# A change to a kernel

A Trainium2 kernel in Tile. Each change is traced through the code before it is run; then its result is given, and at the end why.

## The inputs

From the reference program:

~~~python
D_MODEL = 1024
BATCH = 1
SEQ = 512
DEPTH = 2
HEAD_DIM = 64
SB_HEADS = 8
SB_WIDTH = SB_HEADS * HEAD_DIM
NSA_HEADS = 8
NSA_KV_HEADS = 2
NSA_GROUP = NSA_HEADS // NSA_KV_HEADS
NSA_WIDTH = NSA_HEADS * HEAD_DIM
NSA_KV_WIDTH = NSA_KV_HEADS * HEAD_DIM
NSA_BRANCHES = 3
CMP_LEN = 32
CMP_STRIDE = 16
CMP_HIDDEN = 256
SEL_BLOCK = 64
SEL_TOP_N = 8
WINDOW = 512
Q_BLOCK = 128
ROPE_THETA = 10000.0
NORM_EPS = 1e-6
FORCED_BONUS = 1e4
NEG_INF = -1e30
IN_SPLITS = (SB_WIDTH, SB_WIDTH, SB_WIDTH, SB_WIDTH,
             NSA_WIDTH,
             NSA_KV_WIDTH, NSA_KV_WIDTH,
             NSA_KV_WIDTH, NSA_KV_WIDTH,
             NSA_KV_WIDTH, NSA_KV_WIDTH,
             NSA_BRANCHES * NSA_HEADS,
             NSA_WIDTH,
             D_MODEL, D_MODEL)
N_IN = 4 * SB_WIDTH + NSA_WIDTH + 6 * NSA_KV_WIDTH + NSA_BRANCHES * NSA_HEADS + NSA_WIDTH + 2 * D_MODEL
kernel_name = 'hybrid_stickbreak_nsa_block'
_drawn_inputs = setup_inputs
def setup_inputs(seed: int = 0) -> dict:
    key = jax.random.key(seed)
    ks = jax.random.split(key, 14)
    f32 = jnp.float32
    x = jax.random.normal(ks[0], (BATCH, SEQ, D_MODEL), f32)
    offsets = jax.random.randint(ks[1], (BATCH, 1), 0, SEQ, dtype=jnp.int32)
    positions = (jnp.arange(SEQ, dtype=jnp.int32)[None, :] + offsets).astype(jnp.int32)
    norm_g = 1.0 + 0.02 * jax.random.normal(ks[2], (DEPTH, D_MODEL), f32)
    w_in = jax.random.normal(ks[3], (DEPTH, D_MODEL, N_IN), f32) * D_MODEL ** -0.5
    q_norm_g = 1.0 + 0.02 * jax.random.normal(ks[4], (DEPTH, HEAD_DIM), f32)
    k_norm_g = 1.0 + 0.02 * jax.random.normal(ks[5], (DEPTH, NSA_BRANCHES, HEAD_DIM), f32)
    cmp_pe = 0.1 * jax.random.normal(ks[6], (DEPTH, 2, CMP_LEN, HEAD_DIM), f32)
    cmp_w1 = jax.random.normal(ks[7], (DEPTH, 2, CMP_LEN * HEAD_DIM, CMP_HIDDEN), f32) * (CMP_LEN * HEAD_DIM) ** -0.5
    cmp_b1 = 0.01 * jax.random.normal(ks[8], (DEPTH, 2, CMP_HIDDEN), f32)
    cmp_w2 = jax.random.normal(ks[9], (DEPTH, 2, CMP_HIDDEN, HEAD_DIM), f32) * CMP_HIDDEN ** -0.5
    w_up_a = jax.random.normal(ks[10], (DEPTH, SB_WIDTH, D_MODEL), f32) * SB_WIDTH ** -0.5
    w_up_b = jax.random.normal(ks[11], (DEPTH, NSA_WIDTH, D_MODEL), f32) * NSA_WIDTH ** -0.5
    w_out = jax.random.normal(ks[12], (DEPTH, D_MODEL, D_MODEL), f32) * D_MODEL ** -0.5
    return {'x': x, 'positions': positions, 'norm_g': norm_g, 'w_in': w_in,
            'q_norm_g': q_norm_g, 'k_norm_g': k_norm_g, 'cmp_pe': cmp_pe,
            'cmp_w1': cmp_w1, 'cmp_b1': cmp_b1, 'cmp_w2': cmp_w2,
            'w_up_a': w_up_a, 'w_up_b': w_up_b, 'w_out': w_out}
def setup_inputs(seed=0):
    import zlib
    import numpy as np
    out = dict(_drawn_inputs(seed))
    spreads = {}
    factors = {'norm_g': 5.504, 'q_norm_g': 8.0, 'k_norm_g': 8.0, 'cmp_pe': 4.383, 'cmp_b1': 8.0}
    for name, (base, spread) in spreads.items():
        noise = np.random.default_rng([zlib.crc32(name.encode()), seed]).standard_normal(out[name].shape)
        drawn = base * np.exp(spread * noise) if base else spread * noise
        out[name] = __import__('jax').numpy.asarray(drawn.astype(out[name].dtype))
    for name, factor in factors.items():
        out[name] = (out[name] * factor).astype(out[name].dtype)
    return out
~~~

## The kernel

This version passes the check below. Parts that the changes do not touch are left out, as marked.

~~~python
import heapq
import math
from collections import deque
from contextlib import ExitStack
import numpy as np
import concourse.bass as bass
import concourse.tile as tile
from concourse import mybir
from concourse._compat import with_exitstack
from concourse.masks import make_identity
F32 = mybir.dt.float32
F32R = mybir.dt.float32r
BF16 = mybir.dt.bfloat16
I32 = mybir.dt.int32
AF = mybir.ActivationFunctionType
ALU = mybir.AluOpType
AX = mybir.AxisListType
PSUM = bass.MemoryType.PSUM
P = 128
S = 512
D = 1024
KD = D // P
NT = S // P
DEPTH = 2
NIN = 5912
HD = 64
C_SQ, C_SK, C_SV, C_SZ, C_NQ = 0, 512, 1024, 1536, 2048
C_KC, C_VC, C_KS, C_VS, C_KW, C_VW = 2560, 2688, 2816, 2944, 3072, 3200
C_NG, C_NZ, C_GA, C_GB = 3328, 3352, 3864, 4888
NCMP = 31
EPS = 1e-6
NEG = -1e30
VN = 280
PRIO = 300
FIRST_R = 6
N_WARM = (3, 2, 2, 3)
LAT = {'norm': 5.0, 'mlp_t': 6.5, 'mlp_w2': 3.5, 'mlp_k': 16.0, 'sb0': 3.0, 'sb': 4.5, 'ang': 1.5, 'sin': 0.5}
PRIO_SB = 600
PRIO_EV = 900
X_GAP = (3.5, 3.4)
Y_GAP = 1.5
Y_LAT = (8.5, 8.0, 8.0, 10.0)
N_GATE = 13
@with_exitstack
def kernel_body(
    ctx: ExitStack,
    tc: tile.TileContext,
    x: bass.AP,
    positions: bass.AP,
# ... lines 50 to 63 left out
):
    nc = tc.nc
    V, A, T, G = nc.vector, nc.scalar, nc.tensor, nc.gpsimd
    ctx.enter_context(tc.manual_schedule(engines={mybir.EngineType.PE}))
    cp = ctx.enter_context(tc.tile_pool(name="cp", bufs=1))
    hp = ctx.enter_context(tc.tile_pool(name="hp", bufs=KD))
    wraw = ctx.enter_context(tc.tile_pool(name="wraw", bufs=4))
    wsp = ctx.enter_context(tc.tile_pool(name="wsp", bufs=3))
    zp = ctx.enter_context(tc.tile_pool(name="zp", bufs=1))
    gp = ctx.enter_context(tc.tile_pool(name="gp", bufs=1))
    wk = ctx.enter_context(tc.tile_pool(name="wk", bufs=6))
    ps = ctx.enter_context(tc.tile_pool(name="ps", bufs=1, space=PSUM))
    dram = ctx.enter_context(tc.tile_pool(name="dr", bufs=1, space=bass.MemoryType.DRAM))
    def bank(tag, bufs):
        return ps.tile([P, 512], F32, tag=tag, name=tag, bufs=bufs)
    def acc_bank():
        return bank("acc", 2)
    def s_bank():
        return bank("S", 4)
    def o_bank():
        return bank("o", 1)
    def t_bank():
        return bank("tp", 1)
    gin = cp.tile([16, P], F32, name="gin")
    nc.scalar.dma_start(gin, norm_g.rearrange("l (k p) -> (l k) p", p=P))
    cst = cp.tile([P, 34], F32, name="cst")
    nc.scalar.dma_start(cst, consts_in)
    mpos_i = cp.tile([HD, 32], I32, name="mpos_i")
# ... lines 92 to 95 left out
    identf = cp.tile([P, P], F32, name="identf")
    make_identity(nc, identf)
    identb = cp.tile([P, P], BF16, name="identb")
    V.tensor_copy(identb, identf)
    onesf = cp.tile([P, P], F32, name="onesf")
    V.memset(onesf, 1.0)
    eps_t = cp.tile([P, 1], F32, name="eps_t")
    V.memset(eps_t, EPS)
    halfpi = cp.tile([P, 1], F32, name="halfpi")
    V.memset(halfpi, math.pi / 2)
    xs = [dram.tile([KD, P, S], F32, name=f"xs{l}") for l in range(depth)]
    r_bc = cp.tile([P, S], F32, name="r_bc")
    r_col = cp.tile([P, NT], F32, name="r_col")
    cols = cp.tile([P, 32], F32, name="cols")
    with tc.high_priority(offset=3000):
        pt = t_bank()
# ... lines 112 to 115 left out
    def order(ins, before):
        tc.add_manual_dep(ins.ins, before.ins.name,
                          mybir.DependencyInfo(mybir.DependencyClass.NoSync, mybir.DependencyReason.DATA),
                          reason="table order")
    def load_table(name, after=()):
        ld = tc.keep_in_program_order(A.preload_act_table_set(name))
        for i in after:
            order(ld, i)
        return ld
    def load_exp_ln(after=()):
        return load_table("natural_log_exp_and_others", after)
    lns, exps, sigs = deque(maxlen=10), deque(maxlen=10), deque(maxlen=2)
    def act_ln(dst, src, **kw):
        lns.append(act_exp(dst, src, AF.Ln, **kw))
    def sigmoid_exp_ln(dst, src):
        A.activation(dst, src, AF.Abs)
        A.activation(dst, dst, AF.Exp, scale=-1.0)
        act_ln(dst, dst, bias=1.0)
        V.scalar_tensor_tensor(dst, src, 0.0, dst, op0=ALU.min, op1=ALU.subtract)
        A.activation(dst, dst, AF.Exp)
    def copy_pool(dst, src):
        G.tensor_scalar(dst, src, 1.0, 0.0, op0=ALU.mult, op1=ALU.add)
    blk = cp.tile([P, P], F32, name="blk")
# ... lines 139 to 141 left out
    nones = cp.tile([P, P], F32R, name="nones")
    V.tensor_scalar(nones, onesf, -1.0, None, op0=ALU.mult)
    scr = wk.tile([P, P], F32, tag="wk", name="scr")
    G.affine_select(scr, onesf, pattern=[[-1, P]], compare_op=ALU.is_ge, fill=0.0, base=0, channel_multiplier=1)
    ntri = cp.tile([P, P], F32R, name="ntri")
    V.tensor_scalar(ntri, scr, -1.0, None, op0=ALU.mult)
    zero = wk.tile([P, P], F32, tag="wk", name="zero")
    V.memset(zero, 0.0)
    mk_sb = cp.tile([P, P], F32, name="mk_sb")
    V.memset(mk_sb, -NEG)
    G.affine_select(mk_sb, mk_sb, pattern=[[1, P]], compare_op=ALU.is_gt, fill=NEG, base=0, channel_multiplier=-1)
    mk_n = cp.tile([P, 2, P], BF16, name="mk_n")
    mtmp2 = wk.tile([P, P], F32, tag="wk", name="mtmp2")
# ... lines 155 to 157 left out
    mk_c = cp.tile([P, NT, 32], F32, name="mk_c")
# ... lines 159 to 163 left out
    valid = cp.tile([P, NT], F32, name="valid")
# ... lines 165 to 170 left out
    MAGIC = 12582912.0
    def reduce_angle(ang, kt):
        V.tensor_scalar(kt, ang, 1.0 / (2 * math.pi), MAGIC, op0=ALU.mult, op1=ALU.add)
        V.tensor_scalar(kt, kt, MAGIC, None, op0=ALU.subtract)
        for c in (C1, C2, C3):
            V.scalar_tensor_tensor(ang, kt, -c, ang, op0=ALU.mult, op1=ALU.add)
        V.tensor_scalar(ang, ang, -3.1415925, 3.1415925, op0=ALU.max, op1=ALU.min)
    cos_t = cp.tile([P, S], F32, name="cos_t")
    sin_t = cp.tile([P, S], F32, name="sin_t")
    cos_m = cp.tile([HD, 32], F32, name="cos_m")
    sin_m = cp.tile([HD, 32], F32, name="sin_m")
    pe_t = cp.tile([P, DEPTH, 2, 32], F32, name="pe_t")
    vcz = cp.tile([P, 2, P], F32, name="vcz")
# ... lines 184 to 187 left out
    def act_exp(dst, src, func, **kw):
        ins = A.activation(dst, src, func, **kw)
        if sin_tab.n > 0:
            sin_tab.n -= 1
            order(ins, sin_tab.load)
        return ins
    def angles_load():
        pos_i = wk.tile([P, S], I32, tag="wk", name="pos_i")
        nc.sync.dma_start(pos_i, positions[0:1, :].to_broadcast([P, S]))
        pc.later(LAT["ang"], lambda: angles_reduce(pos_i))
    def angles_reduce(pos_i):
        V.tensor_copy(sin_t, pos_i)
        V.tensor_scalar(sin_t, sin_t, cst[:, 0:1], None, op0=ALU.mult)
        reduce_angle(sin_t, cos_t)
        V.tensor_copy(sin_m, mpos_i)
        mp1 = cp.tile([HD, 1], F32, name="mp1")
        V.tensor_reduce(mp1, sin_m, axis=AX.X, op=ALU.add)
        V.tensor_scalar(mp1, mp1, 1.0 / 32, None, op0=ALU.mult)
        V.tensor_scalar(sin_m, cst[:HD, 2:34], mp1, None, op0=ALU.mult)
        reduce_angle(sin_m, cos_m)
        pc.later(LAT["sin"], angles_sin)
    def angles_sin():
        A.activation(cos_t, sin_t, AF.Abs)
        A.activation(cos_m, sin_m, AF.Abs)
        sins = [A.activation(cos_t, cos_t, AF.Sin, bias=halfpi, scale=-1.0),
                A.activation(sin_t, sin_t, AF.Sin, scale=cst[:, 1:2]),
                A.activation(cos_m, cos_m, AF.Sin, bias=halfpi[:HD], scale=-1.0),
                A.activation(sin_m, sin_m, AF.Sin)]
        for i in sins:
            for j in lns:
                order(i, j)
        sin_tab.load, sin_tab.n = load_exp_ln(sins), 8
    def finish_r(hs):
        pr = t_bank()
        T.matmul(pr, onesf, hs.ssq, start=True, stop=True)
        y0 = wk.tile([P, S], F32, tag="wk", name="ry0")
        yy = wk.tile([P, S], F32, tag="wk", name="ryy")
# ... lines 225 to 227 left out
        vv = wk.tile([P, S], F32, tag="wk", name="rvv")
# ... lines 229 to 232 left out
    def finish_r_col():
        pt = t_bank()
        for i in range(NT):
            T.transpose(pt[:, i * 2:i * 2 + 1], r_bc[0:1, i * P:(i + 1) * P], identf[0:1, 0:1])
        V.tensor_copy(r_col, pt[:, 0:2 * NT].rearrange("p (i t) -> p i t", t=2)[:, :, 0])
    def split_x(hs, l, k, xk):
        hh = hp.tile([P, S], F32R, tag="hh", name="hh")
        hl = hp.tile([P, S], F32R, tag="hl", name="hl")
        gc = cols[:, l * KD + k:l * KD + k + 1]
        A.activation(hh, xk, AF.Copy, scale=gc)
        V.scalar_tensor_tensor(hl, xk, gc, hh.bitcast(F32), op0=ALU.mult, op1=ALU.subtract)
        hs.hh.append(hh)
        hs.hl.append(hl)
    def x_block(hs, l, k, xk):
        G.dma_start(xs[l][k], xk)
        sq = wk.tile([P, S], F32, tag="wk", name="xsq")
        if k == 0:
            A.activation(hs.ssq, xk, AF.Square)
        else:
            A.activation(sq, xk, AF.Square)
            V.tensor_add(hs.ssq, hs.ssq, sq)
        split_x(hs, l, k, xk)
    def new_h():
        hs = H()
        hs.hh, hs.hl = [], []
        hs.ssq = cp.tile([P, S], F32, tag="ssq", name="ssq")
        return hs
    class Pacer:
        def __init__(self):
            self.now = 0.0
            self.seq = 0
            self.due = []
            self.fill = deque()
        def tick(self, us):
            self.now += us
        def later(self, us, fn):
            self.seq += 1
            heapq.heappush(self.due, (self.now + us, self.seq, fn))
        def run_due(self, force=False):
            while self.due and (force or self.due[0][0] <= self.now):
                heapq.heappop(self.due)[2]()
                force = False
        def step(self):
            self.run_due()
            if self.fill:
                if next(self.fill[0], "end") == "end":
                    self.fill.popleft()
                return True
            if self.due:
                self.run_due(force=True)
                return True
            return False
        def pump(self, us):
            end = self.now + us
            while self.now < end and self.fill:
                self.step()
        def until(self, cond):
            while not cond():
                assert self.step()
        def drain(self):
            while self.step():
                pass
    pc = Pacer()
    def mm(out, lhsT, rhs, start, stop, us, **kw):
        T.matmul(out, lhsT, rhs, start=start, stop=stop, **kw)
        pc.tick(us)
    def tr(out, in_, ident):
        T.transpose(out, in_, ident)
        pc.tick(0.11)
    W = H()
    W.plan, W.raw, W.split, W.i, W.ahead, W.first = [], {}, {}, 0, 3, 3
    def w_load(i):
        key = W.plan[i]
        kind, l = key[0], key[1]
        raw = wraw.tile([P, 1120], F32, tag="raw", name="raw")
# ... lines 308 to 341 left out
    def w_split(i):
# ... lines 343 to 347 left out
        hi = wsp.tile([P, 1120], F32R, tag="hi", name="whi")[:, :n].rearrange("p (k c) -> p k c", k=rv.shape[1])
        lo = wsp.tile([P, 1120], F32R, tag="lo", name="wlo")[:, :n].rearrange("p (k c) -> p k c", k=rv.shape[1])
# ... lines 350 to 354 left out
    def w_ahead(i):
        for j in range(i, min(i + 4, len(W.plan))):
            if j not in W.raw:
                w_load(j)
        for j in range(i, min(i + W.ahead, len(W.plan))):
            if j not in W.split:
                w_split(j)
    def w_get(*key):
        i = W.i
        assert W.plan[i] == key, (W.plan[i], key)
        W.i += 1
        w_ahead(i)
        return W.split[i]
    def gemm_k(po, wh, wl, ah, al):
        n = len(ah)
        for k in range(n):
            mm(po, wh[:, k], ah[k], k == 0, False, 0.216)
            mm(po, wl[:, k], ah[k], False, False, 0.216)
            mm(po, wh[:, k], al[k], False, k == n - 1, 0.216)
    def gemm(po, wh, wl, ah, al):
        n = len(ah)
        for k in range(n):
            mm(po, wh[:, k], ah[k], k == 0, False, 0.216)
            yield
            mm(po, wh[:, k], al[k], False, False, 0.216)
            yield
        for k in range(n):
            mm(po, wl[:, k], ah[k], False, k == n - 1, 0.216)
            yield
    def proj(l, kind, c):
        wh, wl = w_get(kind, l, c)
        po = acc_bank()
        yield from gemm(po, wh, wl, hs.hh, hs.hl)
        return po
    def proj_tok(l, pieces, evac):
# ... lines 390 to 392 left out
        for i in range(NT):
            po = acc_bank()
            sl = slice(i * P, (i + 1) * P)
            for k in range(KD):
                wh, wl = (h0, h1)[k // 4]
                hh, hl = hs.hh[k][:, sl], hs.hl[k][:, sl]
                mm(po[:, :n], hh, wh[:, k % 4], k == 0, False, 0.113)
                mm(po[:, :n], hh, wl[:, k % 4], False, False, 0.113)
                mm(po[:, :n], hl, wh[:, k % 4], False, k == KD - 1, 0.113)
                yield
            evac(i, po)
    def wkt(name):
        return wk.tile([P, S], F32, tag="wk", name=name)
    def norm_rope(po, gcol, copy, done):
        xq = wkt("xq")
        sq = wkt("sq")
        with tc.high_priority(offset=PRIO_EV):
            V.tensor_mul(xq, po, r_bc)
            A.activation(sq, xq, AF.Square)
        def rest():
            pm = t_bank()
            mm(pm, blk, sq, True, True, 0.86)
            y0 = wkt("y0")
            vv = sq
            with tc.high_priority(offset=PRIO):
                act_ln(y0, pm, bias=eps_t)
# ... lines 419 to 432 left out
            V.tensor_add(rot, xq, rot)
            done(rot)
        pc.later(LAT["norm"], rest)
    def stack_q(X, q):
        for g in range(2):
            a, b = slice(g * HD, (g + 1) * HD), slice((1 - g) * HD, (2 - g) * HD)
            A.activation(X[a, g], q[a], AF.Copy)
            V.tensor_sub(X[b, g], q[a], X[a, g].bitcast(F32))
    VS_P = [((C_SV + c * 256, 256),) for c in range(2)]
    VN_P = ((C_VS, 128), (C_VW, 152))
    def sb_plan(l, j):
        return [("col", l, C_SQ + j * P), ("col", l, C_SK + j * P)]
    def tok_plan(l, p):
        return [("tok", l, p, 0), ("tok", l, p, 1)]
    X_FILL = [('q', 0), ('sq', 1), ('sk', 1), ('sq', 2), ('sk', 2), ('cmp', 0), ('q', 1), ('mlp', 0), ('vs', 1), ('mlp', 1), ('sq', 3), ('sk', 3), ('k', 0), ('mlp', 2), ('q', 2), ('mlp', 3), ('k', 1), ('q', 3), ('vn', 0)]
    Y_FILL = [("z", 0), ("g", 0), ("g", 1), ("g", 2), ("g", 3), ("z", 1), ("g", 4), ("g", 5), ("z", 2),
              ("g", 6), ("g", 7), ("z", 3)] + [("g", a) for a in range(8, N_GATE)]
    G_TAGS = [("gv", 4), ("sph0", 2), ("spl0", 2), ("e", 2), ("w", 2), ("sK2", 2), ("gx", 2)]
    def gate_col(a):
        return (C_GA, C_GB)[a % 2] + a // 2 * P
    def g_tile(tag, dt=F32, n=S):
        return gp.tile([P, n], dt, tag=tag, name=tag, bufs=dict(G_TAGS)[tag])
    def fill_plan(l, kind, a):
        if kind == "vs":
            return tok_plan(l, VS_P[a])
        if kind == "vn":
            return tok_plan(l, VN_P)
        if kind == "mlp":
            return [("w1", l, 0, a), ("w1", l, 1, a)]
        if kind == "cmp":
            return [("col", l, C_KC), ("col", l, C_VC)]
        if kind == "z":
            return [("col", l, C_SZ + a * P), ("pair", l, C_NZ + a * HD)]
        if kind == "q":
            return [("pair", l, C_NQ + a * HD)]
        return [("col", l, {"sq": C_SQ + a * P, "sk": C_SK + a * P, "k": (C_KS, C_KW)[a % 2],
                            "g": gate_col(a)}[kind])]
    for l in range(depth):
        W.plan += sb_plan(l, 0) + tok_plan(l, VS_P[0])
        for kind, a in X_FILL:
            W.plan += fill_plan(l, kind, a)
        for kind, a in Y_FILL:
# ... lines 475 to 479 left out
    x_sb = [zp.tile([P, D], F32, tag=f"y{i}", name=f"x_sb{i}") for i in range(NT)]
# ... lines 481 to 484 left out
    ssc = cp.tile([P, 4, 2 * NT], F32, name="ssc")
    keep = tc.keep_in_program_order
    def first_sq(i):
        with tc.high_priority(offset=3000):
            xv = x_sb[i].rearrange("p (h s) -> p h s", h=2)
            keep(A.activation(g_tile("gx"), xv[:, 0], AF.Square, accum_out=ssc[:, 0, 2 * i:2 * i + 1]))
            keep(V.scalar_tensor_tensor(g_tile("gx"), xv[:, 1], 1.0, xv[:, 1], op0=ALU.mult, op1=ALU.mult,
                                        accum_out=ssc[:, 0, 2 * i + 1:2 * i + 2]))
    def first_tr(ks):
        pos = [s_bank() for _ in ks]
        for i in range(NT):
            if len(ks) > 1:
                for _ in range(N_WARM[i]):
                    T.matmul(warm[:, :P], onesf, onesf, start=True, stop=True)
            for po, k in zip(pos, ks):
                tr(po[:, i * P:(i + 1) * P], x_sb[i][:, k * P:(k + 1) * P], identf)
        return pos
    first_xk = []
    def first_x(k, po):
        xk = g_tile(("e", "w", "sph0", "spl0")[k % 4])
        hh = hp.tile([P, S], F32R, tag="hh", name="hh")
        hl = hp.tile([P, S], F32R, tag="hl", name="hl")
        gc = cols[:, k:k + 1]
        with tc.high_priority(offset=3000):
            keep(A.copy(xk, po))
            G.tensor_scalar(hh, xk, gc, 0.0, op0=ALU.mult, op1=ALU.add)
            keep(V.scalar_tensor_tensor(hl, xk, gc, hh.bitcast(F32), op0=ALU.mult, op1=ALU.subtract))
        first_xk.append(xk)
        hs.hh.append(hh)
        hs.hl.append(hl)
    def first_r():
# ... lines 516 to 526 left out
        for i in range(NT):
            dg = wk.tile([P, P], F32, tag="wk", name="dg")
# ... lines 529 to 531 left out
    def first_r_bc(dgs):
        po = t_bank()
        for i in range(NT):
            mm(po[:, i * P:(i + 1) * P], onesf, dgs[i], True, True, 0.214)
        A.copy(r_bc, po)
    def first_pe():
        smin = wk.tile([8, 2, HD], F32, tag="wk", name="smin")
        pein = wk.tile([P, 2, HD], F32, tag="wk", name="pein")
# ... lines 540 to 543 left out
        def first_pe_t():
            pt = t_bank()
            T.transpose(pt[:, 0:P], pein.rearrange("p a d -> p (a d)"), identf)
            T.transpose(pt[:, P:P + 8], smin.rearrange("p a d -> p (a d)"), identf[0:8, 0:8])
            V.tensor_copy(pe_t.rearrange("p l a c -> p (l a c)"), pt[:, 0:P])
            V.tensor_scalar(cols[:, 16:18], pt[:, P:P + 2], -1.0 / 16, None, op0=ALU.mult)
            V.tensor_scalar(cols[:, 18:24], pt[:, P + 2:P + 8], -0.5, None, op0=ALU.mult)
        pc.later(8.0, first_pe_t)
    for l in range(depth):
        yt = [None] * 4
        last = l == depth - 1
        with ExitStack() as lc:
            at = lc.enter_context(tc.tile_pool(name=f"at{l}", bufs=1, reuse_waits="tile"))
            sb_in, n_in, n_q = {}, {}, {}
            done = set()
            kN1 = [at.tile([P, NT, 2, P], F32R, name=f"kN1{g}") for g in range(2)]
            kN2 = at.tile([P, NT, 2, P], F32R, name="kN2")
            vN = at.tile([P, NT, VN], F32, name="vN")
            w2t = at.tile([P, 2, 2, HD], F32, name="w2t")
            gkc = at.tile([HD, HD], F32, name="gkc")
            kC = at.tile([P, 2, 2, 32], F32R, name="kC")
            f_t = [zp.tile([P, 8, P], F32, tag=f"y{2 + hf}", name=f"f_t{hf}") for hf in range(2)]
            f_v = [f.rearrange("p k (a g c) -> p k a g c", a=2, g=2) for f in f_t]
            def prep_vs(c):
                def evac_s(i, po):
                    with tc.high_priority(offset=PRIO_EV):
                        V.tensor_scalar(vS[i][:, c * 256:(c + 1) * 256], po[:, :256], r_col[:, i:i + 1], None,
                                        op0=ALU.mult)
                yield from proj_tok(l, VS_P[c], evac_s)
                done.add(("vs", c))
            def prep_vn():
                def evac_n(i, po):
                    with tc.high_priority(offset=PRIO_EV):
                        A.activation(vN[:, i], po[:, :VN], AF.Copy, scale=r_col[:, i:i + 1])
                yield from proj_tok(l, VN_P, evac_n)
                vg = wk.tile([P, NT, VN - 256], F32, tag="wk", name="vg")
                V.tensor_copy(vg, vN[:, :, 256:])
                sigmoid_exp_ln(vN[:, :, 256:], vg)
                done.add("vn")
            def prep_cmp():
                for f in f_v:
# ... lines 585 to 601 left out
            def prep_k(b):
                po = yield from proj(l, "col", (C_KS, C_KW)[b])
                def fin(kk):
                    kv = kk.rearrange("p (i k) -> p i k", i=NT)
                    for g in range(2):
                        gs = slice(g * HD, (g + 1) * HD)
                        A.activation(kN1[g][gs, :, b], kv[gs], AF.Copy)
                        V.tensor_copy(kN1[g][(1 - g) * HD:(2 - g) * HD, :, b], kv[gs])
                        V.tensor_sub(kN2[gs, :, b], kv[gs], kN1[g][gs, :, b].bitcast(F32))
                    done.add(("k", b))
                norm_rope(po, cols[:, 18 + 3 * l + 1 + b:18 + 3 * l + 2 + b], A.copy, fin)
            mlp = H()
            def prep_mlp(q):
                wm = [w_get("w1", l, a, q) for a in range(2)]
                if q == 0:
                    mlp.u = at.tile([P, 256], F32, name="mlp_u")
                    b1t = wk.tile([P, 256], F32, tag="wk", name="b1t")
                    for a in range(2):
                        nc.sync.dma_start(b1t[a * HD:(a + 1) * HD], cmp_b1[l, a:a + 1].to_broadcast([HD, 256]))
                        nc.sync.dma_start(w2t[:, a], cmp_w2[l, a].rearrange("(t p) d -> p t d", p=P))
                    nc.sync.dma_start(gkc, k_norm_g[l, 0:1].to_broadcast([HD, HD]))
                    mlp.acc = b1t
                po = acc_bank()
                for k in range(4):
                    kc = q * 4 + k
                    for a in range(2):
                        mm(po[a * HD:(a + 1) * HD, :256], f_t[kc // 8][:, kc % 8, a * HD:(a + 1) * HD],
                           wm[a][:, k], k == 0, k == 3, 0.44)
                        yield
                with tc.high_priority(offset=PRIO_EV):
                    V.tensor_add(mlp.u, po[:, :256], mlp.acc)
                mlp.acc = mlp.u
                if q == 3:
                    mlp_act()
            def mlp_act():
                with tc.high_priority(offset=PRIO_SB):
                    u1 = mlp.u
                    s1 = g_tile("e", n=256)
                    sigmoid_exp_ln(s1, u1)
                    V.tensor_mul(u1, u1, s1)
                    pc.later(LAT["mlp_t"], lambda: mlp_t(u1))
            def mlp_t(u1):
                with tc.high_priority(offset=PRIO_SB):
                    pt = t_bank()
                    for t in range(2):
                        tr(pt[:, t * P:(t + 1) * P], u1[:, t * P:(t + 1) * P], identf)
                    ht = g_tile("w", n=256).rearrange("p (t c) -> p t c", t=2)
                    V.tensor_copy(ht.rearrange("p t c -> p (t c)"), pt[:, :256])
                    hv2 = g_tile("w", n=256).rearrange("p (t a c) -> p t a c", t=2, a=2)
                    for t in range(2):
                        V.tensor_copy(hv2[:, t], ht[:, t:t + 1, HD:P].to_broadcast([P, 2, HD]))
                    pc.later(LAT["mlp_w2"], lambda: mlp_w2(ht, hv2))
            def mlp_w2(ht, hv2):
                with tc.high_priority(offset=PRIO_SB):
                    pt = t_bank()
                    for t in range(2):
                        mm(pt[0:HD, 0:HD], ht[:, t, 0:HD], w2t[:, 0, t], t == 0, t == 1, 0.2, skip_group_check=True)
                    for t in range(2):
                        mm(pt[:, HD:P], hv2[:, t].rearrange("p a c -> p (a c)"), w2t[:, 1, t], False, t == 1, 0.2,
                           skip_group_check=True)
                    kc_t = at.tile([HD, HD], F32, name="kc_t")
                    V.tensor_copy(kc_t, pt[0:HD, 0:HD])
                    for i2 in range(2):
                        for g in range(2):
                            rs = slice(i2 * HD + g * 32, i2 * HD + g * 32 + 32)
                            V.tensor_copy(vcz[rs, i2, g * HD:(g + 1) * HD], pt[rs, HD:P])
                    ksq = at.tile([HD, HD], F32, name="ksq")
                    ksv = at.tile([HD, 4], F32, name="ksv")
                    A.activation(ksq, kc_t, AF.Square, accum_out=ksv[:, 0:1])
                    V.tensor_scalar(ksv[:, 0:1], ksv[:, 0:1], 1.0 / HD, EPS, op0=ALU.mult, op1=ALU.add)
                    A.activation(ksv[:, 1:2], ksv[:, 0:1], AF.Ln)
# ... lines 673 to 678 left out
                    kr = at.tile([HD, 2, HD], F32, name="kr")
# ... lines 680 to 685 left out
                    V.tensor_copy(kr[:, 1], kr[:, 0])
                    pc.later(LAT["mlp_k"], lambda: mlp_k(kr))
            def mlp_k(kr):
                with tc.high_priority(offset=PRIO_SB):
                    pt = t_bank()
                    tr(pt[:, 0:HD], kr.rearrange("p a d -> p (a d)"), identf[0:HD, 0:HD])
                    ptv = pt[:, 0:HD].rearrange("p (g c) -> p g c", g=2)
                    A.activation(kC[:, :, 0], ptv, AF.Copy)
                    for g in range(2):
                        a, b = slice(g * HD, (g + 1) * HD), slice((1 - g) * HD, (2 - g) * HD)
                        V.tensor_sub(kC[a, g, 1], ptv[a, g], kC[a, g, 0].bitcast(F32))
                        V.memset(kC[b, g, 1].bitcast(F32), 0.0)
                    done.add("cmp")
            def sb_tiles(j):
                R = H()
                R.sX = px.tile([P, 2, S], F32R, tag="sX", name="sX", bufs=2)
                R.sK1 = px.tile([P, 2, S], F32R, tag="sK1", name="sK1", bufs=2)
                R.sK2 = g_tile("sK2", F32R)
                return R
            def sb_evac_q(R, po):
                q = wkt("q")
                with tc.high_priority(offset=PRIO_EV):
                    V.scalar_tensor_tensor(q, po, 0.125, r_bc, op0=ALU.mult, op1=ALU.mult)
                    stack_q(R.sX, q)
            def sb_evac_k(R, po):
                kk = wkt("kk")
                with tc.high_priority(offset=PRIO_EV):
                    V.tensor_mul(kk, po, r_bc)
                    for g in range(2):
                        gs = slice(g * HD, (g + 1) * HD)
                        A.activation(R.sK1[gs, g], kk[gs], AF.Copy)
                        V.tensor_copy(R.sK1[(1 - g) * HD:(2 - g) * HD, g], kk[gs])
                        V.tensor_sub(R.sK2[gs], kk[gs], R.sK1[gs, g].bitcast(F32))
            def proj_sbq(j):
                sb_in[j] = sb_tiles(j)
                po = yield from proj(l, "col", C_SQ + j * P)
                sb_evac_q(sb_in[j], po)
            def proj_sbk(j):
                po = yield from proj(l, "col", C_SK + j * P)
                sb_evac_k(sb_in[j], po)
                pc.later(LAT["sb"], lambda: done.add(("sb", j)))
            def set_nX(j, q):
                nX = at.tile([P, 2, S], F32R, tag="nX", name="nX", bufs=2)
                stack_q(nX, q)
                n_in[j] = nX
            def proj_nq(j):
                po = yield from proj(l, "pair", C_NQ + j * HD)
                def fin(q):
                    if j < 2:
                        set_nX(j, q)
                    else:
                        n_q[j] = g_tile("gx")
                        V.tensor_copy(n_q[j], q)
                    done.add(("q", j))
                norm_rope(po, cols[:, 16 + l:17 + l], A.copy, fin)
            def proj_z(j):
                zt = py.tile([P, 2, S], F32, tag="P", name="zt", bufs=5)
# ... lines 743 to 746 left out
                sg = py.tile([P, 2, S], F32, tag="P", name="sg", bufs=5)
# ... lines 748 to 750 left out
                if j == 0:
                    order(th, tanh_table)
                if ("o", j) in done:
                    V.scalar_tensor_tensor(zt, sg, 1.0, zt, op0=ALU.add, op1=ALU.mult)
                    V.scalar_tensor_tensor(yt[j], yt[j], 0.5, zt, op0=ALU.mult, op1=ALU.mult)
                else:
                    V.scalar_tensor_tensor(yt[j][:, 1], sg[:, 1], 1.0, zt[:, 1], op0=ALU.add, op1=ALU.mult)
                    V.scalar_tensor_tensor(zt[:, 0], sg[:, 0], 1.0, zt[:, 0], op0=ALU.add, op1=ALU.mult)
                    V.scalar_tensor_tensor(yt[j][:, 0], yt[j][:, 0], 0.5, zt[:, 0], op0=ALU.mult, op1=ALU.mult)
                done.add(("z", j))
            gates = {}
            g_tags = [t for t, b in G_TAGS for _ in range(b)]
            def proj_g(a):
                po = yield from proj(l, "col", gate_col(a))
                g = g_tile(g_tags[a])
                with tc.high_priority(offset=PRIO_EV):
                    V.tensor_mul(g, po, r_bc)
                gates[a] = g
            def sb_qk(t):
                j, kb = t // NT, NT - 1 - t % NT
                R = sb_in[j]
# ... lines 772 to 774 left out
                for h, z in enumerate(zb):
                    mm(z[:, :n], R.sK1[:, h, ks], R.sX[:, h, kb * P:], True, False, n * .00043)
                for h, z in enumerate(zb):
                    gs = slice(h * HD, (h + 1) * HD)
                    mm(z[:, :n], R.sK2[gs, ks], R.sX[gs, h, kb * P:], False, True, n * .00043)
                with tc.high_priority(offset=PRIO_SB):
                    for h in range(2):
# ... lines 782 to 788 left out
                        sp = [g_tile(f"sp{t}0", F32R) if kb == 0 else px.tile([P, n], F32R, tag=f"sp{t}{kb}", name="sp", bufs=2)
# ... lines 790 to 794 left out
            def sb_cs(t):
                j, kb = t // NT, NT - 1 - t % NT
                R = sb_in[j]
                n = S - kb * P
                R.w[kb] = []
                for h in range(2):
                    z = R.z[kb][h]
                    for kk in (kb + 1, kb) if kb < NT - 1 else (kb,):
                        off = (kk - kb) * P
                        for u in range(2):
                            mm(z[:, off:n], ntri if kk == kb else nones, R.sp[h, kk][u], False,
                               kk == kb and u == 1, 0.04 + (n - off) * .00034, skip_group_check=True)
                    w = g_tile("w")
                    with tc.high_priority(offset=PRIO_SB):
                        act_exp(w[:, :n], z[:, :n], AF.Exp)
                    R.w[kb].append(w)
                if 0 < kb < NT - 1:
                    for h in range(2):
                        sb_sum(R, h, kb, n - P)
            def sb_sum(R, h, kb, n):
                (h0, l0), (h1, l1) = R.sp[h, kb], R.sp[h, kb + 1]
                h0, l0 = h0[:, P:], l0[:, P:]
                tt = wk.tile([P, 2, 256], F32, tag="wk", name="sum")
                t1, t2 = tt[:, 0, :n], tt[:, 1, :n]
                with tc.high_priority(offset=PRIO_SB):
                    G.tensor_add(t1, h0.bitcast(F32), h1.bitcast(F32))
                    G.tensor_add(t2, l0.bitcast(F32), l1.bitcast(F32))
                    G.tensor_add(t1, t1, t2)
                    copy_pool(h0, t1)
                    G.tensor_sub(l0, t1, h0.bitcast(F32))
            def sb_pv(t):
                j, kb = t // NT, NT - 1 - t % NT
                R = sb_in[j]
# ... lines 828 to 834 left out
                if kb == 0:
                    yt[j] = zp.tile([P, 2, S], F32, tag=f"y{j}", name="y")
                    A.activation(yt[j][:, 0], R.o, AF.Copy)
            def cmp_qk(j):
# ... lines 839 to 846 left out
                sc = py.tile([P, NT, 2, 32], F32, tag="sc", name="sc", bufs=1)
                st = py.tile([P, 3, NT, 2], F32, tag="st", name="st", bufs=2)
# ... lines 849 to 861 left out
            def cmp_t(sc):
                pt = t_bank()
                scf = sc.rearrange("p i g c -> p (i g c)")
                for t in range(2):
                    tr(pt[:, t * P:(t + 1) * P], scf[:, t * P:(t + 1) * P], identf)
                pcT = py.tile([P, 2, P], F32, tag="pcT", name="pcT", bufs=1)
                A.activation(pcT.rearrange("p t q -> p (t q)"), pt[:, :256], AF.Copy)
                return pcT
            def cmp_pv(pcT):
                o = o_bank()
                for i in range(NT):
                    mm(o[:, i * P:(i + 1) * P], vcz[:, i % 2], pcT[:, i // 2], i == 0, False, 0.22,
                       skip_group_check=True)
                return o
            def n_halves(i):
                return [(0, min(2, i + 1))] + ([(2, i + 1)] if i > 1 else [])
            def nsa_qk(j, i):
                nX = n_in[j]
                qs = slice(i * P, (i + 1) * P)
                nk = i + 1
                halves = n_halves(i)
                nh = len(halves)
                pr = [py.tile([P, NT, 2, P], F32, tag="P", name="pr", bufs=5) for _ in range(2)]
                mx = py.tile([P, 2, 2, 2], F32, tag="mx", name="mx", bufs=3)
                dn = py.tile([P, 2, 2, 2], F32, tag="dn", name="dn", bufs=3)
                rc = py.tile([P, 2, 2], F32, tag="rc", name="rc", bufs=3)
                sb = [[s_bank() for _ in halves] for _ in range(2)]
                for hf, (a, b) in enumerate(halves):
                    w = (b - a) * 256
                    for g in range(2):
                        mm(sb[g][hf][:, :w], nX[:, g, qs], kN1[g][:, a:b].rearrange("p k t c -> p (k t c)"),
                           True, False, w * .00043)
                    for g in range(2):
                        gs = slice(g * HD, (g + 1) * HD)
                        mm(sb[g][hf][:, :w], nX[gs, g, qs], kN2[gs, a:b].rearrange("p k t c -> p (k t c)"),
                           False, b < nk, w * .00043)
                for g in range(2):
                    mm(sb[g][-1][:, w - 256:w], identb, mk_n.rearrange("p t c -> p (t c)"), False, True, 0.11)
                for g in range(2):
                    sbk = []
                    for hf, (a, b) in enumerate(halves):
                        sbk.append(sb[g][hf][:, :(b - a) * 256].rearrange("p (k t c) -> p t k c", t=2, c=P))
                        V.tensor_reduce(mx[:, hf, g], sbk[-1], axis=AX.XY, op=ALU.max, negate=True)
                    if nh == 2:
                        V.tensor_tensor(mx[:, 0, g], mx[:, 0, g], mx[:, 1, g], op=ALU.min)
                    for hf, (a, b) in enumerate(halves):
                        for t in range(2):
                            exps.append(A.activation(pr[g][:, a:b, t], sbk[hf][:, t], AF.Exp,
                                                     bias=mx[:, 0, g, t:t + 1], accum_out=dn[:, hf, g, t:t + 1]))
                    if nh == 2:
                        V.tensor_add(dn[:, 0, g], dn[:, 0, g], dn[:, 1, g])
                    V.reciprocal(rc[:, g], dn[:, 0, g])
                    V.tensor_mul(rc[:, g], rc[:, g],
                                 vN[:, i, 264:280].rearrange("p (t g r) -> p t g r", t=2, g=2)[:, :, g, j])
                    for t in range(2):
                        V.tensor_scalar(pr[g][:, :nk, t], pr[g][:, :nk, t], rc[:, g, t:t + 1], None, op0=ALU.mult)
                return pr
            def nsa_pv(o, pr, i, gap):
# ... lines 920 to 922 left out
                def pv(kb, pT):
                    for t in range(2):
                        for g in range(2):
                            mm(o[g * HD:(g + 1) * HD, qs], vN[:, kb, t * P + g * HD:t * P + (g + 1) * HD],
                               pT[:, g, t], False, kb == nk - 1 and t == 1, 0.115, skip_group_check=True)
                for kb in range(nk):
                    pt = t_bank()
# ... lines 930 to 933 left out
                    pT = py.tile([P, 2, 2, P], F32, tag="pT", name="pT", bufs=3)
# ... lines 935 to 943 left out
                pv(*pend)
            fills = {"sq": proj_sbq, "sk": proj_sbk, "vs": prep_vs, "cmp": lambda a: prep_cmp(), "k": prep_k,
                     "mlp": prep_mlp, "vn": lambda a: prep_vn(), "q": proj_nq, "g": proj_g, "z": proj_z}
            eng.copy = copy_pool if l > 0 else A.copy
            with ExitStack() as lx:
                px = lx.enter_context(tc.tile_pool(name=f"px{l}", bufs=1, reuse_waits="tile"))
                vS = [g_tile("gv") for _ in range(NT)]
                R = sb_in[0] = sb_tiles(0)
# ... lines 952 to 961 left out
                def first_mm(k, u, part=(0, 1)):
                    wh, wl = pq[u]
                    if 0 in part:
                        mm(po[u], wh[:, k], hs.hh[k], k == 0, False, 0.216)
                        mm(po[u], wl[:, k], hs.hh[k], False, False, 0.216)
                    if 1 in part:
                        mm(po[u], wh[:, k], hs.hl[k], False, k == KD - 1, 0.216)
                if l == 0:
                    for k, b in enumerate(pos4):
# ... lines 971 to 1007 left out
                sb_evac_k(R, po[1])
                pc.later(LAT["sb0"], lambda: done.add(("sb", 0)))
                pc.fill.append(prep_vs(0))
                pc.fill.extend([fills[kind](a) for kind, a in X_FILL])
                NS = 4 * NT
                for t in range(NS + 2):
                    if t >= 2:
                        pc.until(lambda: ("vs", (t - 2) // (2 * NT)) in done)
                        sb_pv(t - 2)
                    if t < NS:
                        j = t // NT
                        pc.until(lambda: ("sb", j) in done)
                        R = sb_in[j]
                        if t % NT == 0:
                            R.sp, R.z, R.w = {}, {}, {}
                        sb_qk(t)
                    pc.pump(X_GAP[0])
                    if 1 <= t <= NS:
                        sb_cs(t - 1)
                    pc.pump(X_GAP[1])
                pc.until(lambda: "cmp" in done and "vn" in done and ("k", 1) in done and ("q", 3) in done)
            with ExitStack() as ly:
                py = ly.enter_context(tc.tile_pool(name=f"py{l}", bufs=1, reuse_waits="tile"))
                pc.fill.extend([fills[kind](a) for kind, a in Y_FILL])
                sc = cmp_qk(0)
                pr = {0: nsa_qk(0, 0)}
                ready = pc.now + Y_LAT[0]
                for u in range(16):
                    j, i = u // NT, u % NT
                    pc.pump(ready - pc.now)
                    if u == 0:
                        pcT = cmp_t(sc)
                    if u < 15:
                        j2 = (u + 1) // NT
                        pc.until(lambda: j2 in n_in)
                        pr[u + 1] = nsa_qk(j2, (u + 1) % NT)
                        ready = pc.now + Y_LAT[(u + 1) % NT]
                        if i == 2 and j < 2:
                            set_nX(j + 2, n_q[j + 2])
                    if i == 0:
                        o = cmp_pv(pcT)
                    nsa_pv(o, pr.pop(u), i, Y_GAP)
                    if i == 2 and j < 3:
                        pc.until(lambda: j + 1 in n_in)
                        sc = cmp_qk(j + 1)
                    if i == 3:
                        if ("z", j) in done:
                            V.scalar_tensor_tensor(yt[j][:, 1], o, 0.5, yt[j][:, 1], op0=ALU.mult, op1=ALU.mult)
                        else:
                            A.activation(yt[j][:, 1], o, AF.Copy)
                        done.add(("o", j))
                        if j < 3:
                            pcT = cmp_t(sc)
                pc.drain()
        eng.copy = A.copy
        with ExitStack() as lc:
            up = lc.enter_context(tc.tile_pool(name=f"up{l}", bufs=1, reuse_waits="tile"))
            yh, yl = [], []
            for b in range(2):
                for j in range(4):
                    th = up.tile([P, S], F32R, name=f"yh{b}{j}")
                    tl = up.tile([P, S], F32R, name=f"yl{b}{j}")
# ... lines 1070 to 1073 left out
            def run(g):
                try:
                    while True:
                        next(g)
                except StopIteration as e:
                    return e.value
# ... lines 1080 to 1083 left out
            for m in range(KD):
# ... lines 1085 to 1095 left out
                if m < 4:
                    t2 = zp.tile([P, 2, S], F32R, tag=f"y{m}", name="m")
                    th, tl = t2[:, 0], t2[:, 1]
                else:
                    th = up.tile([P, S], F32R, name=f"mh{m}")
                    tl = up.tile([P, S], F32R, name=f"ml{m}")
# ... lines 1102 to 1119 left out
                    def store(n=n, xk=xk):
                        pt = s_bank()
                        for i in range(NT):
                            tr(pt[:, i * P:(i + 1) * P], xk[:, i * P:(i + 1) * P], identf)
                        xo2 = g_tile("w").rearrange("p (i c) -> p i c", i=NT)
                        A.activation(xo2.rearrange("p i c -> p (i c)"), pt, AF.Copy)
                        nc.sync.dma_start(out[0].rearrange("(i p) c -> p i c", p=P)[:, :, n * P:(n + 1) * P], xo2)
# ... lines 1127 to 1133 left out
_INS = ['x', 'positions', 'norm_g', 'w_in', 'q_norm_g', 'k_norm_g', 'cmp_pe', 'cmp_w1', 'cmp_b1', 'cmp_w2',
        'w_up_a', 'w_up_b', 'w_out']
_OUTS = [((1, S, D), 'float32')]
def shape_constants():
    inv = (10000.0 ** (-np.arange(32) / 32.0)).astype(np.float32)
    c = np.zeros((P, 34), np.float32)
    c[:, 0] = inv[np.arange(P) % 32]
    c[:, 1] = np.where(np.arange(P) % HD < 32, -1.0, 1.0)
    c[:, 2:] = inv
    return c
def kernel(**inputs):
    import concourse.bacc as _bacc
    from concourse.bass_utils import run_bass_kernel_spmd as _run
    nc = _bacc.Bacc("TRN2", target_bir_lowering=False, num_devices=1)
    arrays, args = {}, []
    given = [(n, np.ascontiguousarray(inputs[n])) for n in _INS] + [("consts", shape_constants())]
    for name, a in given:
        arrays[f"in_{name}_dram"] = a
        args.append(nc.dram_tensor(f"in_{name}_dram", a.shape, mybir.dt.from_np(a.dtype), kind="ExternalInput").ap())
    for i, (shape, dtype) in enumerate(_OUTS):
        dt = mybir.dt.from_np(np.dtype(dtype))
        args.append(nc.dram_tensor(f"out_{i}_dram", shape, dt, kind="ExternalOutput").ap())
# ... lines 1156 to 1160 left out
~~~

## The check

Each version is built for the chip and then run in the instruction-level simulator with its race detector on. The run must end, and the outputs must be finite and agree with the reference within bounds. A version can fail by a data race, a semaphore race, a deadlock, NaN or inf, wrong values, a read of memory that it has not written, or a refusal by the build. The simulator fills memory that was never written with NaN and refuses most reads of bytes that still belong to an earlier tile. Tile gives a tile its slot at its first write; tiles of one tag take their slots in the order in which the code first writes them, while other ready work may be reordered; a deadlock over slots is found when the kernel is built.

## Change 1, to the kernel above

~~~diff
--- before.py
+++ after.py
@@ -34,7 +34,7 @@
 PRIO = 300
 FIRST_R = 6
 N_WARM = (3, 2, 2, 3)
-LAT = {'norm': 5.0, 'mlp_t': 6.5, 'mlp_w2': 3.5, 'mlp_k': 16.0, 'sb0': 3.0, 'sb': 4.5, 'ang': 1.5, 'sin': 0.5}
+LAT = {'norm': 5.0, 'mlp_t': 11.0, 'mlp_w2': 5.0, 'mlp_k': 20.0, 'sb0': 3.0, 'sb': 4.5, 'ang': 1.5, 'sin': 0.5}
 PRIO_SB = 600
 PRIO_EV = 900
 X_GAP = (3.5, 3.4)
@@ -444,7 +444,8 @@
         return [("col", l, C_SQ + j * P), ("col", l, C_SK + j * P)]
     def tok_plan(l, p):
         return [("tok", l, p, 0), ("tok", l, p, 1)]
-    X_FILL = [('q', 0), ('sq', 1), ('sk', 1), ('sq', 2), ('sk', 2), ('cmp', 0), ('q', 1), ('mlp', 0), ('vs', 1), ('mlp', 1), ('sq', 3), ('sk', 3), ('k', 0), ('mlp', 2), ('q', 2), ('mlp', 3), ('k', 1), ('q', 3), ('vn', 0)]
+    X_FILL = [('q', 0), ('sq', 1), ('sk', 1), ('cmp', 0), ('sq', 2), ('sk', 2), ('vs', 1), ('mlp', 0), ('mlp', 1), ('sq', 3),
+              ('sk', 3), ('mlp', 2), ('q', 1), ('mlp', 3), ('k', 0), ('k', 1), ('vn', 0), ('q', 2), ('q', 3)]
     Y_FILL = [("z", 0), ("g", 0), ("g", 1), ("g", 2), ("g", 3), ("z", 1), ("g", 4), ("g", 5), ("z", 2),
               ("g", 6), ("g", 7), ("z", 3)] + [("g", a) for a in range(8, N_GATE)]
     G_TAGS = [("gv", 4), ("sph0", 2), ("spl0", 2), ("e", 2), ("w", 2), ("sK2", 2), ("gx", 2)]
@@ -1025,7 +1026,7 @@
                     if 1 <= t <= NS:
                         sb_cs(t - 1)
                     pc.pump(X_GAP[1])
-                pc.until(lambda: "cmp" in done and "vn" in done and ("k", 1) in done and ("q", 3) in done)
+                pc.until(lambda: "cmp" in done and "vn" in done and ("k", 1) in done and ("q", 1) in done)
             with ExitStack() as ly:
                 py = ly.enter_context(tc.tile_pool(name=f"py{l}", bufs=1, reuse_waits="tile"))
                 pc.fill.extend([fills[kind](a) for kind, a in Y_FILL])
@@ -1043,6 +1044,7 @@
                         pr[u + 1] = nsa_qk(j2, (u + 1) % NT)
                         ready = pc.now + Y_LAT[(u + 1) % NT]
                         if i == 2 and j < 2:
+                            pc.until(lambda: ("q", j + 2) in done)
                             set_nX(j + 2, n_q[j + 2])
                     if i == 0:
                         o = cmp_pv(pcT)
~~~

### Trace

1. The hunks in order.
- `LAT`: `mlp_t` 6.5→11, `mlp_w2` 3.5→5, `mlp_k` 16→20. This delays users of PSUM tag `tp`, `gp` tag `w` and `done.add("cmp")`.
- `X_FILL` is reordered, with 19 entries as before. It touches `W.plan`, `acc`, `wk`, `nX`, `gx`, `f_t` (tags `y2`, `y3`) and `vS`.
- The X exit waits for `("q", 1)` instead of `("q", 3)`.
- A new `pc.until` on `("q", j + 2)` stands before `set_nX(j + 2, n_q[j + 2])`.

2. Is the weight order kept? `W.plan` and `pc.fill` are both built from `X_FILL`, and `step` runs only `self.fill[0]`. Leftover X fills stay ahead of `Y_FILL` in the deque, so `assert W.plan[i] == key` holds.

3. Producers before readers.
- `cmp` precedes mlp 0 to 3, which run in order, so `mlp.u` exists at q = 0.
- `until` on `("vs", 1)` and `("sb", j)` guards `sb_pv` and `sb_qk`.
- `("k", 0)` is absent from the exit condition, but its `rest` is queued before that of k 1 with the same 5.0 delay, so `kN1[g][:, :, 0]` is written first.
- `cmp_qk(0)` needs `n_in[0]`, set through `('q', 0)`, the first entry of `X_FILL`.

4. `f_t` shares tags `y2`, `y3` with `yt[2]`, `yt[3]` at one slot each. `yt[2]` is written in `sb_pv(11)` at t = 13, and PE order is fixed by `manual_schedule`. Are the readers of `f_t[0]` (mlp 0, 1) traced earlier? At t = 12 the loop waits for `("sb", 3)`, and mlp 0 and 1 precede `('sq', 3)`. This closes.

5. `f_t[1]` is read by mlp 2 and 3, and `yt[3]` is written at t = 17. Paced fill time after sk 3: mlp 2 is 8×0.44 = 3.5, q 1 is 24×0.216 = 5.2 plus 0.86, mlp 3 is 3.5, about 13 in total. The `sb` delay of 4.5 covers part of it, and each t pumps 6.9. mlp 3 therefore ends near t = 13, well before 17.

6. When does the exit condition hold? Call T the end of mlp 3. "cmp" arrives at about T+11+5+20 plus ticks, T+37. Fills after T: k 0 and k 1 at about 6 each, vn at 96×0.113 = 10.8, q 2 and q 3 at 5.2 each. That puts vn's end at T+23 in pure fill time.
- `sb_qk`, `sb_cs` and `sb_pv` also tick the clock. Sixteen to twenty units over t = 13..17, a guess and not a count, would move vn's end to about T+40.
- So the exit probably falls at or just after the end of vn, with q 2 and q 3 wholly or partly left for the Y phase.

7. Do leftover fills touch the closed pool `px`? `proj_nq` uses `wk`, `acc`, `tp`, `gp` and `at`, and nothing of `px`. Its closure over `l` is unchanged within the layer, and `pc.drain()` ends the Y phase.

8. Tag `gx` has 2 slots: `n_q[2]`, `n_q[3]`, then gates. `g_tags` lists gv 0–3, sph0 4–5, spl0 6–7, e 8–9, w 10–11, sK2 12–13, gx 14–15. With `N_GATE = 13` the Y fills stop at a = 12, so no gate takes `gx` while `n_q` is live. The new `until` guarantees `n_q[j + 2]` exists; the lambda is evaluated at once, with j = 0 at u = 2 and j = 1 at u = 6.

9. `nX` has 2 slots. `set_nX(2)` at u = 2 follows `nsa_qk(0, 3)`, the last reader of `n_in[0]`, as before. q 1 takes the second slot before the exit.

10. Tag `w` (2 slots): `ht` and `hv2` are taken in `mlp_t` and released by PE matmuls in `mlp_w2`, now 5.0 later. Can a cycle form? `sb_cs(t-1)` writes two `w` tiles read by `sb_pv` at the start of the next t.
- If `mlp_t` fires in the `X_GAP[1]` pump, its PE transposes precede `sb_pv`, and the copy to `ht` waits on `sb_pv`, holding the single `tp` bank. A `tp` matmul from `rest` traced before that `sb_pv` would close a cycle.
- If `mlp_t` fires before `sb_cs` and `mlp_w2` after the next `sb_pv`, the Exp waits for slots freed only by `mlp_w2`, which sits behind `sb_pv` on PE. That needs `sb_cs` plus the 3.4 pump to last under 5.0 after `mlp_t`; in this loop `run_due` runs only inside `step`.
- `mlp_t` lands at T+11, about t = 14 or 15, inside this loop. In the first pump case, the rest of the gap, `sb_cs` ticks (about 0.5 to 2.5) and 3.4 total 4 to 9, mostly above 5.0. Exact ticks lie in the left-out lines of `sb_pv`, so the placement cannot be fixed.

11. `wk` (6 slots) now serves `xq`, `sq`, `y0` during Y; `nsa_qk` and `nsa_pv` draw on `py`, so pressure is low. Ln and Exp traced in Y are ordered against tables only by left-out lines; the Trainium skill, "ScalarE: Activation LUTs", says the back end normally places a load before each activation needing one.

12. No fault is certain. The riskiest new read is `n_q[j + 2]`, closed by the added `pc.until`. The open risk is the `w`/`tp` slot cycle of step 10, which depends on pacing and would show as a deadlock at build. The forecast is a pass with moderate confidence.

Verdict before the run: it passes the check (chance of passing: 62 in 100).

### Result

The version read memory that it had not written, or went out of bounds.

~~~text
RuntimeError: Attempt to read data for psum tensor tp_1952 (id: 75) accessed memory that's potentially conflicting with
  - tp_1882 (line 78, id: 73)
~~~

## Trying a fix

The message says that a read of `tp_1952` meets bytes still owned by `tp_1882`, the tile before it in the one `tp` bank. `mlp_w2` fits. Its `start` matmul covers only `pt[0:HD, 0:HD]`, so it clears the written-bits of partitions 0 to 63. The products into `pt[:, HD:P]` never start, so on partitions 64 to 127 they add wherever old bits are set. After `mlp_t` directly, columns 64 to 127 are clear, since the second transpose clears the bank and sets 128 to 255. A `norm_rope` matmul into all of `pm` sets them again. Likely that of `("k", 1)` now falls between, through the new order of `X_FILL` and `mlp_w2` at 5.0. The repair here is to clear all four quadrants inside `mlp_w2`, which holds under any pacing; restoring delays would not.

~~~diff
--- before.py
+++ after.py
@@ -657,8 +657,8 @@
                     pt = t_bank()
                     for t in range(2):
-                        mm(pt[0:HD, 0:HD], ht[:, t, 0:HD], w2t[:, 0, t], t == 0, t == 1, 0.2, skip_group_check=True)
+                        mm(pt[:, HD:P], hv2[:, t].rearrange("p a c -> p (a c)"), w2t[:, 1, t], t == 0, t == 1, 0.2,
+                           skip_group_check=True)
                     for t in range(2):
-                        mm(pt[:, HD:P], hv2[:, t].rearrange("p a c -> p (a c)"), w2t[:, 1, t], False, t == 1, 0.2,
-                           skip_group_check=True)
+                        mm(pt[0:HD, 0:HD], ht[:, t, 0:HD], w2t[:, 0, t], False, t == 1, 0.2, skip_group_check=True)
                     kc_t = at.tile([HD, HD], F32, name="kc_t")
                     V.tensor_copy(kc_t, pt[0:HD, 0:HD])
~~~

The wide product now comes first with `start` at t = 0 and clears the bank on all 128 partitions. The narrow one then finds columns 0 to 63 clear, overwrites at t = 0 and adds at t = 1. Slots, tile order and clock ticks stay the same, so no new slot cycle arises. The remaining risk is a second fault hidden so far, such as the leftover q fills in the Y phase or table order in left-out lines. A pass is likely. Chance of passing: 88 in 100.

The patched version passed the check.

The pass confirms that the missing clear in `mlp_w2` was the fault, though not which `rest` came between; the patched version was not run on a chip. The patch cures the fault and gives up nothing of the change. The try's likely `("k", 1)` rested on left-out ticks. From the end of mlp 3, its `rest` is due at 5.18 + 5.18 + 0.86 + 5.0 = 16.22 at the earliest, plus attention ticks, hardly before `mlp_w2`; that of `("k", 0)` fits better.

## Why change 1 failed

By the Trainium skill, "PSUM — Partial Sum Buffer", a start clears written-bits over the whole bank, but only in the quadrants its matmul writes; a matmul without it adds where a bit is set. Before the change only pacing protected `mlp_w2`: it was due 3.5 after `mlp_t`, likely with no `rest` between.

By the same page a chip would raise no error and put wrong sums into `vcz` (not run).

The trace in hindsight. No step opened the matmuls of `mlp_w2`. Step 1 noted "This delays users of PSUM tag `tp`", and step 10 saw "A `tp` matmul from `rest`" moving among these callbacks, but tested it only for a slot cycle. It was assumed unchecked that each `tp` tile is independent of the bank's previous user.

The printed lines show otherwise: `False` as start on `pt[:, HD:P]`, `skip_group_check=True`, and a starting matmul that covers 64 partitions. Placing `rest` of k 0 and k 1 against the new 5.0 gap would have shown that a full-bank writer could come in between.

Step 12's "riskiest new read is `n_q[j + 2]`" was therefore wrong. The "Sixteen to twenty units" of step 6 cannot be recounted, since the ticks of `sb_pv` are left out. Step 10's "about 0.5 to 2.5" for `sb_cs` does not match its printed ticks, which come to 0.33 at `kb` 3 and 1.54 at `kb` 0. The `w`/`tp` deadlock of step 10 did not arise: the failing version built, and the patched version, with the same delays and fill order, passed.

To carry over. When delays or fill order change which tile precedes another in a one-slot PSUM tag, check every matmul group there that has no start flag. Earlier starts on the same tile must together cover all the quadrants that the group writes, or on trn2 the region must first be set to zero. Otherwise the result depends on the bits the previous user left.
